# Two-layer encoder with state-space, attention and pooling branches and an MLP

A Trainium2 kernel in Tile, and a series of changes to it. Each change is traced through the code, then its result is given.

The kernel keeps the residual `h` in SBUF as eight 128-row blocks of 272 tokens and runs two layers of normalization, projections, three mixing branches and an MLP. Weight chunks stream through three `raw` slots by SP-queue loads; most are split into a rounded high part and a remainder, and `product` adds three matmuls per block. State-space tables, scans, rotary embedding, attention and pooling are generators that `pump` advances between projections, with their matmuls pinned in program order. Tiles of one tag share a fixed number of slots, and the scheduler inserts the semaphores that order writers, readers and slot reuse.

## The inputs

The reference program's inputs, by name, type and shape:

~~~text
x: float32 [1, 256, 1024]
meta_tokens: float32 [16, 1024]
norm_mix: float32 [2, 1024]
w_in: float32 [2, 1024, 4864]
attn_sink: float32 [2, 8]
ssm_lam_re: float32 [2, 2, 32, 64]
ssm_lam_im: float32 [2, 2, 32, 64]
ssm_log_dt: float32 [2, 2, 32]
ssm_b_re: float32 [2, 2, 32, 64, 16]
ssm_b_im: float32 [2, 2, 32, 64, 16]
ssm_c_re: float32 [2, 2, 32, 16, 64]
ssm_c_im: float32 [2, 2, 32, 16, 64]
ssm_d: float32 [2, 512]
ssm_glu_w: float32 [2, 512, 512]
ssm_glu_b: float32 [2, 512]
pool_w: float32 [2, 4, 128, 128]
pool_scale: float32 [2, 512]
w_branch: float32 [2, 3, 512, 1024]
w_out: float32 [2, 1024, 1024]
norm_mlp: float32 [2, 1024]
w_up: float32 [2, 1024, 4096]
w_down: float32 [2, 4096, 1024]
norm_final: float32 [1024]
~~~

## The kernel

This version passes the check below. Parts that the changes do not touch are left out, as marked.

~~~python
import math
from contextlib import ExitStack
import numpy as np
import concourse.bass as bass
import concourse.tile as tile
from concourse import mybir
from concourse._compat import with_exitstack
F32 = mybir.dt.float32
F32R = mybir.dt.float32r
I32 = mybir.dt.int32
AF = mybir.ActivationFunctionType
ALU = mybir.AluOpType
PSUM = bass.MemoryType.PSUM
DRAM = bass.MemoryType.DRAM
P = 128
D = 1024
KT = 8
NT = 272
NM = 16
DEPTH = 2
G = 32
LG = DEPTH * G
T = 4
C = NT // T
HC = C // 2
EPS = 1e-6
MAGIC = 12582912.0
# ... lines 28 to 33 left out
BOOST = 10.0
STEPS = 0
CAP = 1.0
FLAG = 16
LAGT = 1
# ... lines 39 to 42 left out
LAGP = 3
# ... lines 44 to 47 left out
SLAG = 1
ULAG = 3
LAGH = 2
TAIL = 3
AHEAD = 3
SPLIT = 2
WARM = 5
TB = 5
WINDOWS = (2, 4, 8, 16)
TWO_PI = 6.283185
EXP_C = (0.0013814601844534258, 0.008368715218959944, 0.04166838788830009, 0.1666652064534539,
         0.4999999344869878, 1.0)
SIN_C = (-0.00019517298882327887, 0.008332178145231697, -0.16666654943681816)
COS_C = (2.4438451419793905e-05, -0.0013887367514012659, 0.04166664686640138, -0.5)
C_ID, C_ONE, C_J, C_EDGE, C_MASK, C_MMETA = 0, 128, 256, 291, 355, 899
C_W = 1171
B_B, B_C, B_M, B_COS, B_SIN, B_RHO = 0, 1024, 2304, 2560, 2840, 3120
B_W = 3392
def _r(ap):
    return ap.bitcast(F32R)
@with_exitstack
def encoder(ctx: ExitStack, tc: tile.TileContext, a: dict, out: bass.AP):
    nc = tc.nc
    V, S, PO, SY = nc.vector, nc.scalar, nc.gpsimd, nc.sync
    late = []
    class TE:
        @staticmethod
        def matmul(*args, **kw):
            i = nc.tensor.matmul(*args, **kw)
            return tc.keep_in_program_order(i) if late else i
        @staticmethod
        def transpose(*args, **kw):
            i = nc.tensor.transpose(*args, **kw)
            return tc.keep_in_program_order(i) if late else i
    cp = ctx.enter_context(tc.tile_pool(name="cp", bufs=1))
    wp = ctx.enter_context(tc.tile_pool(name="wp", bufs=1))
    sp = ctx.enter_context(tc.tile_pool(name="sp", bufs=1))
    pm = ctx.enter_context(tc.tile_pool(name="pm", bufs=1, space=PSUM))
    dp = ctx.enter_context(tc.tile_pool(name="dp", bufs=1, space=DRAM))
    h = cp.tile([P, KT, NT], F32, name="h")
    xh = cp.tile([P, KT, NT], F32, name="xh")
    xl = cp.tile([P, KT, NT], F32, name="xl")
    consts = cp.tile([P, C_W], F32, name="consts")
    vecs = cp.tile([P, 76], F32, name="vecs")
    ident = consts[:, C_ID : C_ID + P]
    ones = consts[:, C_ONE : C_ONE + P]
    jtab = consts[:, C_J : C_J + HC + 1]
    def gain(n, k):
        return vecs[:, n * KT + k : n * KT + k + 1]
    def glu_b(l, m):
        return vecs[:, 40 + 4 * l + m : 41 + 4 * l + m]
    def pscale(l, m):
        return vecs[:, 48 + 4 * l + m : 49 + 4 * l + m]
    def slots(i, name):
        return cp.tile([P, 8, NT], F32, tag=f"slots{i}", name=name, bufs=1)
    ys = {}
    def ybuf(b, t):
        return ys[b][:, t, :], ys[b][:, 4 + t, :]
    def mm_tile(name):
        return pm.tile([P, 512], F32, tag="mm", name=name, bufs=3)
    def aux_tile(name):
        return pm.tile([P, 512], F32, tag="aux", name=name, bufs=2)
    def tmp(name):
        return sp.tile([P, NT], F32, tag="tmp", name=name, bufs=TB)
    pin = tc.keep_in_program_order
    chunks = []
    made = {}
    def plan(ap, split=True):
        chunks.append((ap, split))
        return len(chunks) - 1
    WHOLE = {(0, 0), (0, 2)}
    raws = []
    def need(i, pinned=False):
        for j in range(len(raws), min(i + AHEAD + 1, len(chunks))):
            raws.append(wp.tile([P, 8, P], F32, tag="raw", name=f"raw{j}", bufs=3))
            SY.dma_start(raws[j][:, : chunks[j][0].shape[1], :], chunks[j][0])
        for j in range(len(made), min(i + SPLIT + 1, len(chunks))):
            hi, lo = None, raws[j]
            if chunks[j][1]:
                hi = wp.tile([P, 8, P], F32, tag="hi", name=f"hi{j}", bufs=3)
                lo = wp.tile([P, 8, P], F32, tag="lo", name=f"lo{j}", bufs=3)
                S.activation(_r(hi), raws[j], AF.Copy)
                i_ = V.tensor_sub(_r(lo), raws[j], hi)
                if pinned:
                    pin(i_)
            made[j] = (hi, lo)
        if i < 0:
            return None
        hi, lo = made[i]
        return [(hi[:, b, :] if hi is not None else None, lo[:, b, :]) for b in range(8)]
    def whole(i):
        need(i)
        return made[i]
    def first_need(k):
        need(k - SPLIT, pinned=True)
    def product(ps, ws, xs, start=True, stop=True):
        n = len(ws)
        for i, ((wh, wl), (xa, xb)) in enumerate(zip(ws, xs)):
            TE.matmul(ps, _r(wh), _r(xa), start=start and i == 0, stop=False)
            TE.matmul(ps, _r(wh), _r(xb), start=False, stop=False)
            TE.matmul(ps, _r(wl), _r(xa), start=False, stop=stop and i == n - 1)
    ORDER = ((0, 1, 2, 3), (2, 3, 0, 1))
    plans = {}
    for l in range(DEPTH):
        plans[l, "in"] = [plan(a["w_in"][l, m]) for m in (*ORDER[l], *range(4, 11))]
        plans[l, "pool"] = plan(a["pool_w"][l], split=False)
        plans[l, "in"] += [plan(a["w_in"][l, m]) for m in range(11, 14)]
        gg, bb = [], []
        for m in range(4):
            gg += [plan(a["w_in"][l, 14 + 2 * m]), plan(a["w_in"][l, 15 + 2 * m])]
            bb.append(plan(a["w_br"][l, 0, m], split=(l, 0) not in WHOLE))
        plans[l, "g", 0], plans[l, "b", 0] = gg, bb
        plans[l, "g", 1] = [plan(a["w_in"][l, 22 + m]) for m in range(8)]
        gg, bb = [], []
        for m in range(4):
            bb.append(plan(a["w_br"][l, 1, m]))
            gg += [plan(a["w_in"][l, 30 + 2 * m]), plan(a["w_in"][l, 31 + 2 * m])]
        plans[l, "g", 2], plans[l, "b", 1] = gg, bb
        plans[l, "glu"] = [plan(a["glu_w"][l, m]) for m in range(2)]
        plans[l, "b", 2] = [
            plan(a["w_br"][l, 2, m], split=(l, 2) not in WHOLE) for m in range(4)
        ]
        plans[l, "out"] = [plan(a["w_out"][l, m]) for m in range(8)]
        if l == 1:
            plans["mlp"] = [plan(a["w_up"][l, m]) for m in range(LAGH)]
            for m in range(32):
                if m + LAGH < 32:
                    plans["mlp"].append(plan(a["w_up"][l, m + LAGH]))
                plans["mlp"].append(plan(a["w_dt"][m]))
            continue
        for f in range(2):
            plans[l, "up", f] = [plan(a["w_up"][l, 16 * f + m]) for m in range(16)]
            plans[l, "dn", f] = [
                [plan(a["w_dn"][l, m, 2 * f + q]) for q in range(2)] for m in range(8)
            ]
    side = []
    class Side:
        def __init__(self, gen, rate, first=False):
            self.gen, self.rate, self.wait, self.credit = gen, rate, 0, 0.0
            side.insert(0 if first else len(side), self)
        def step(self):
            late.append(1)
            try:
                cost, self.wait = next(self.gen)
                self.credit -= cost
            except StopIteration:
                side.remove(self)
            late.pop()
        def run(self, rate):
            self.wait -= 1
            self.credit = min(self.credit + rate, max(rate, CAP))
            while self in side and self.wait <= 0 and self.credit > 0:
                self.step()
        def finish(self):
            while self in side:
                self.step()
    def pump(boost=0.0):
        for e in list(side):
            e.run(boost or e.rate)
    def first_pumps(after):
        with tc.issue_after(after):
            for _ in range(STEPS):
                pump()
    ssq = cp.tile([P, NT], F32, name="ssq")
    def squares(k, t0):
        hk = h[:, k, t0:]
        if k == 0:
            S.activation(ssq[:, t0:], hk, AF.Square)
        else:
            sq = tmp(f"sq{k}")
            S.activation(sq[:, t0:], hk, AF.Square)
            if k == KT - 1:
                return sq
            V.tensor_add(ssq[:, t0:], ssq[:, t0:], sq[:, t0:])
    def feed(n, k, t0):
        hk = h[:, k, t0:]
        S.activation(_r(xh[:, k, t0:]), hk, AF.Copy, scale=gain(n, k))
        V.scalar_tensor_tensor(
            _r(xl[:, k, t0:]), hk, gain(n, k), xh[:, k, t0:], ALU.mult, ALU.subtract
        )
        return squares(k, t0)
    eps = cp.tile([P, 1], F32, name="eps")
    PO.memset(eps, EPS)
    S.activation(ssq[:, 0:1], eps, AF.Abs_reciprocal_sqrt)
    def stats(name, t0, parts=None):
        parts = parts or [ssq]
        ps = aux_tile(f"ss_{name}")[:, t0:NT]
        for i, p_ in enumerate(parts):
            TE.matmul(ps, ones, p_[:, t0:], start=i == 0, stop=i == len(parts) - 1)
        y = sp.tile([P, NT], F32, tag="rstd", name=f"rstd_{name}", bufs=2)
        x, t = tmp(f"nx_{name}")[:, t0:], tmp(f"nt_{name}")[:, t0:]
        yy = y[:, t0:]
        S.activation(yy, ps, AF.Abs_reciprocal_sqrt, scale=1.0 / D, bias=eps)
        if len(parts) > 2:
            S.activation(x, ps, AF.Copy, scale=1.0 / D, bias=EPS)
        else:
            V.tensor_scalar(x, ps, 1.0 / D, EPS, ALU.mult, ALU.add)
        ia = S.activation(t, yy, AF.Square)
        V.scalar_tensor_tensor(t, t, -0.5, x, ALU.mult, ALU.mult)
        iv = V.scalar_tensor_tensor(yy, t, 1.5, yy, ALU.add, ALU.mult)
        return y, ia.ins, iv.ins
    par = {}
    space = []
    def st(n=1):
        k = next(k for k, (_, o) in enumerate(space) if o + n * G <= _.shape[1])
        t_, o = space[k]
        space[k] = (t_, o + n * G)
        t_ = t_[:, o : o + n * G]
        return t_ if n == 1 else t_.rearrange("p (n g) -> p n g", n=n)
# ... lines 257 to 275 left out
    def twice(c, s, co, so, w):
        V.scalar_tensor_tensor(so, s, 2.0, c, ALU.mult, ALU.mult)
        V.scalar_tensor_tensor(w, s, -2.0, s, ALU.mult, ALU.mult)
        V.tensor_scalar(co, w, 1.0, None, ALU.add)
    lams = {}
    def params_load(l, eng):
        if l == 0:
            space[:] = [(slots(3, "scratch").rearrange("p s n -> p (s n)"), 0)]
        else:
            space[:] = [
                (sp.tile([P, 1024], F32, tag=f"b{i}", name=f"scratch{i}", bufs=1), 0) for i in (1, 2)
            ]
        lams[l] = st(3)
        eng.dma_start(lams[l], a["lam"][l])
    def ssm_params(l):
        if l not in lams:
            params_load(l, SY)
        lam = lams[l]
        lr, li = lam[:, 0], lam[:, 1]
        m5 = st(5)
        mt = m5[:, 1:]
        if not par:
            par.update(
                f4=cp.tile([P, G], F32, name="f4"),
                f=cp.tile([P, 2, G], F32, name="f"),
                f2=cp.tile([P, 2, 8, 2, 4], F32, name="f2"),
                gt=cp.tile([P, 2, 4, 4, 2, 8], F32, name="gt"),
                bz=cp.tile([P, 2, 8, 32], F32, name="bz"),
                ub=cp.tile([P, 2, 4, 2, C], F32, name="ub"),
                rhos=cp.tile([P, DEPTH, G], F32, name="rhos"),
            )
            PO.memset(par["bz"], 0.0)
            PO.memset(par["ub"], 0.0)
        f4, f, f2, gt = par["f4"], par["f"], par["f2"], par["gt"]
        rho = par["rhos"][:, l]
        dt = exp_acc(lam[:, 2])
        yield 3.0, 0
        x, th = st(), st()
# ... lines 314 to 324 left out
        V.tensor_scalar(k, th, 1.0 / (2 * math.pi), MAGIC, ALU.mult, ALU.add)
        V.tensor_scalar(k, k, -MAGIC, None, ALU.add)
        c1 = 6.28125
        c2 = float(np.round((2 * math.pi - c1) * 2**22) / 2**22)
        for c in (c1, c2, 2 * math.pi - c1 - c2):
            V.scalar_tensor_tensor(th, k, -c, th, ALU.mult, ALU.add)
        V.tensor_scalar(f4, th, 4.0 / (2 * math.pi), None, ALU.mult)
        V.tensor_scalar(k, f4, MAGIC, -MAGIC, ALU.add, ALU.add)
        V.tensor_tensor(f4, f4, k, ALU.subtract)
        V.tensor_scalar(th, th, 0.25, None, ALU.mult)
        V.tensor_tensor(z, th, th, ALU.mult)
        V.tensor_scalar(s_, z, SIN_C[0], None, ALU.mult)
# ... lines 337 to 373 left out
        ffd = dp.tile([P, 2, P], F32, name=f"ffd{l}")
# ... lines 375 to 412 left out
    def temp(name):
        return sp.tile([P, 2 * NT], F32, tag="te", name=name, bufs=3)
    prepared = {}
    def prepare(l, q, bun):
# ... lines 417 to 419 left out
        b1 = sp.tile([P, 1024], F32, tag="b1", name=f"b1{nm}", bufs=1)
        b2 = sp.tile([P, 1024], F32, tag="b2", name=f"b2{nm}", bufs=1)
        cc = sp.tile([P, 384], F32, tag="cc", name=f"cc{nm}", bufs=1)
        bc = sp.tile([P, 256], F32, tag="bc", name=f"bc{nm}", bufs=1)
# ... lines 424 to 440 left out
        S.activation(rr, rr, AF.Square)
        S.activation(bun[:, B_COS : B_COS + 280], rr, AF.Copy, scale=-2.0, bias=1.0)
        rho = bun[:, B_RHO : B_RHO + 272].rearrange("p (g j) -> p g j", g=8)
        rh = par["rhos"][:, l, g0 : g0 + 8].unsqueeze(2).to_broadcast([P, 8, HC])
        S.activation(rho, rh, AF.Copy)
        PO.memset(rho[:, :, 0], 0.0)
        yield 1.0, 0
        cv = cc.rearrange("p (x n) -> p x n", n=16)
        cs = bun[:, B_C : B_C + 1280].rearrange("p (c g m) -> p c g m", c=2, g=8)
        cg = bun[:, B_C : B_C + 1280].rearrange("p (x e n) -> p x e n", x=16, e=5)
        S.activation(cg[:, 0:8, 0], cv[:, 0:8], AF.Copy)
        S.activation(cg[:, 8:, 0], cv[:, 8:16], AF.Copy, scale=-1.0)
        ge = [
            gt[:, x, :, q].rearrange("p e c g -> p (c g) e").unsqueeze(3).to_broadcast([P, 16, 4, 16])
            for x in range(2)
        ]
        ce = [cv[:, 8 * x : 8 * x + 16].unsqueeze(2).to_broadcast([P, 16, 4, 16]) for x in range(2)]
        te = bun[:, B_B : B_B + 1024].rearrange("p (x e n) -> p x e n", x=16, e=4)
        o = cg[:, :, 1:]
        V.tensor_tensor(o, ce[0], ge[0], ALU.mult)
        yield 1.2, 0
        V.tensor_tensor(te, ce[1], ge[1], ALU.mult)
        V.tensor_tensor(o, o, te, ALU.subtract)
        yield 2.4, 0
        b1v, b2v = (x.rearrange("p (r c n) -> p r c n", r=4, c=2) for x in (b1, b2))
        bm = bun[:, B_B : B_B + 1024].rearrange("p (r c n) -> p r c n", r=4, c=2)
        bv = bc.rearrange("p (h x n) -> p h x n", h=2, x=8)
        dd = sp.tile([P, 2, 16], F32, tag="dd", name=f"dd{nm}", bufs=1)
        V.tensor_tensor(
            dd, dvec[:, l, q].unsqueeze(2).to_broadcast([P, 2, 16]),
            eye.unsqueeze(1).to_broadcast([P, 2, 16]), ALU.mult,
        )
        td = dp.tile([16, 2, 4, 7, 16], F32, name=f"td{nm}")
        for hb in range(2):
            gs = slice(4 * hb, 4 * hb + 4)
            tq = temp(f"tq{nm}{hb}")
            V.tensor_tensor(
                tq[:, :256].rearrange("p (x y n) -> p x y n", x=2, y=8),
                bv[:, hb].unsqueeze(1).to_broadcast([P, 2, 8, 16]),
                f2[:, :, 2 * q + hb].rearrange("p x c g -> p x (c g)").unsqueeze(3).to_broadcast([P, 2, 8, 16]),
                ALU.mult,
            )
            tv = tq[:, :256].rearrange("p (x c g n) -> p x c g n", x=2, c=2, g=4)
            bt = tq[:, 256:384].rearrange("p (c g n) -> p c g n", c=2, g=4)
            V.tensor_tensor(bt, tv[:, 0], tv[:, 1, ::-1], ALU.add)
            S.activation(bz[:, :, gs, 0:16], bt, AF.Copy)
            c = hb
            te = temp(f"tm{nm}{c}")[:, :512]
            tv = te.rearrange("p (r n) -> p r n", r=4)
            o = bm[:, :, c]
            V.tensor_tensor(o, b1v[:, :, c], b2v[:, :, 0], ALU.mult)
            V.tensor_tensor(tv, b1v[:, :, 1 - c], b2v[:, :, 1], ALU.mult)
            V.tensor_tensor(o, o, tv, ALU.add if c else ALU.subtract)
            yield 2.7, LAGT if hb else 0
        pss = [aux_tile(f"tp{nm}{d}") for d in range(2)]
        for rd in range(2):
            for c in range(2):
                for ct in range(4):
                    g = 4 * rd + ct
                    for d in range(2):
                        r_ = slice(64 * d, 64 * d + 64)
                        TE.matmul(
                            pss[d][32 * ct : 32 * ct + 32, rd * 80 : rd * 80 + 80], bz[r_, c, g], cs[r_, c, g],
                            start=c == 0, stop=c == 1,
                        )
        fw, bw = (x[:, :160].rearrange("p (r e n) -> p r e n", r=2, e=5) for x in pss)
        tz = temp(f"td{nm}")[:, :224].rearrange("p (r e n) -> p r e n", r=2, e=7)
        V.tensor_tensor(dd, bw[:, :, 0], dd, ALU.add)
        S.activation(tz[:, :, 3:7], fw[:, :, 0:4], AF.Copy)
        S.activation(tz[:, :, 0:3], bw[:, :, 2:5], AF.Copy)
        V.tensor_tensor(tz[:, :, 3], tz[:, :, 3], dd, ALU.add)
        for ct in range(4):
            SY.dma_start(td[:, :, ct], tz[32 * ct : 32 * ct + 16])
        yield 0.5, 0
        mv = bun[:, B_M : B_M + 256].rearrange("(b q s) (r n) -> b s q r n", b=2, s=T, r=4)
        tw = td.rearrange("q x (y b) e n -> b q (x y) (e n)", b=2)
        for b in range(2):
            for s in range(T):
                SY.dma_start(mv[b, s], tw[b, :, :, 16 * s : 16 * s + 64])
        prepared[l, q] = True
        yield 0.1, 0
    def bundle(name):
        return sp.tile([P, B_W], F32, tag="bun", name=name, bufs=2)
    bund = dp.tile([2, P, B_W], F32, name="bund")
    dvec = cp.tile([P, DEPTH, 4, 2], F32, name="dvec")
    eye = cp.tile([P, 16], F32, name="eye")
    SY.dma_start(dvec, a["d_vec"])
    SY.dma_start(eye, a["eye"])
    PIECES = ((0, B_C), (B_C, B_M), (B_M, B_W))
    buns = {}
    def prep(l):
        yield from ssm_params(l)
        for q in range(4):
            while l == 0 and q >= 2 and q - 2 not in scanned:
                yield 0.0, 1
            bun = bundle(f"b{l}{q}")
            yield from prepare(l, q, bun)
            if l == 0 or q >= 2:
                buns[l, q] = bun
            else:
                for o, e in PIECES:
                    SY.dma_start(bund[q, :, o:e], bun[:, o:e])
    zt = cp.tile([P, 4, NT], F32, name="zt")
    udram = {}
    scanned = set()
    def scan_quarter(l, q):
        nm = f"{l}_{q}"
        while (l, q) not in udram or (l, q) not in prepared:
            yield 0.0, 1
        if (l, q) in buns:
            bun = buns[l, q]
        else:
            bun = bundle(f"b{l}{q}s")
            for o, e in PIECES:
                SY.dma_start(bun[:, o:e], bund[q, :, o:e])
        u = par["ub"][:, q % 2]
        uv = udram[l, q].rearrange("(b r q) (s c) -> b (q s) r c", r=4, b=2, s=T)
# ... lines 558 to 566 left out
        x = sp.tile([P, 1088], F32, tag="sx", name=f"x{nm}", bufs=1)
        z = sp.tile([P, 1096], F32, tag="sz", name=f"z{nm}", bufs=1)
        xv = x.rearrange("p (t g j) -> p t g j", t=4, g=8)
        zv = z.rearrange("p (t m) -> p t m", t=4)
        runs = (slice(0, 4, 3), slice(1, 3))
        def tab(v, gs, t):
            n = len(range(gs.start, gs.stop, gs.step or 1))
            return v[:, gs, :HC].unsqueeze(1).to_broadcast([P, t, n, HC])
        for hb in range(2):
            ps = pm.tile([P, 1024], F32, tag="ll", name=f"l{nm}{hb}", bufs=1)
# ... lines 577 to 600 left out
        sm = sp.tile([P, 4, 16], F32, tag="sm", name=f"sm{nm}", bufs=1)
# ... lines 602 to 634 left out
        st2 = sp.tile([P, 1088], F32, tag="st2", name=f"st2{nm}", bufs=1)
# ... lines 636 to 657 left out
        yt = sp.tile([P, NT], F32, tag="yt", name=f"yt{nm}", bufs=1)
        S.activation(yt, ps[:, :NT], AF.Copy)
        yd = dp.tile([P, NT], F32, name=f"yd{nm}")
        SY.dma_start(yd, yt)
        yq = sp.tile([P, T, C], F32, tag="yq", name=f"yq{nm}", bufs=1)
# ... lines 663 to 671 left out
    def scans(l):
        scanned.clear()
        for i, q in enumerate(ORDER[l]):
            yield from scan_quarter(l, q)
            if i:
                cold.append(ORDER[l][i - 1])
    def attention(l, kr, qr, vt, waits):
# ... lines 679 to 685 left out
        for gi, (q0, w, mk) in enumerate(groups):
            yps = pm.tile([P, 512], F32, tag="yps", name=f"yps{l}{gi}", bufs=1)
            per = 2 if w == P else 1
            n, hw = 2 * per, per * P
            for tp in range(2 if w == P else 1):
                nm = f"{l}{gi}{tp}"
                sc = sp.tile([P, 4, 4], F32, tag="sc", name=f"sc{nm}", bufs=2)
# ... lines 693 to 699 left out
                for t in range(per):
# ... lines 701 to 716 left out
                    for j in range(2):
                        p_ = sp.tile([P, NT], F32, tag="pp", name=f"p{nm}{j}{t}", bufs=4)
# ... lines 719 to 738 left out
                for i in range(4):
# ... lines 740 to 747 left out
                    if i < 3:
# ... lines 749 to 753 left out
                        pts = sp.tile([P, 512], F32, tag="pts", name=f"pts{nm}{i}", bufs=2)
# ... lines 755 to 760 left out
            yv = yps[:, : 4 * w].rearrange("p (t n) -> p t n", n=w)[:, :, :m]
            S.activation(_r(hi), yv, AF.Copy)
            V.tensor_tensor(_r(lo), yv, hi, ALU.subtract)
            yield 0.6, 0
    def pooling(l, i, u, pw, t0):
# ... lines 766 to 768 left out
        while (1 << n_) < w:
            d1, d2 = (1, 0) if n_ == 0 else (1 << (n_ - 1), 1 << (n_ - 1))
            nlo, nhi = lo + d1, hi - d2
            nx = sp.tile([P, NT + 16], F32, tag="pl", name=f"pl{l}{i}{n_}", bufs=2)
# ... lines 773 to 777 left out
            n_ += 1
        dl = tmp(f"dl{l}{i}")
        uc, sc_ = u[:, 8 : 8 + NT], cur[:, 8 : 8 + NT]
        V.scalar_tensor_tensor(dl, sc_, 1.0 / w, uc, ALU.mult, ALU.subtract)
        eg = consts[:, C_EDGE + 16 * i : C_EDGE + 16 * i + 16]
        de, se, ue = (x.rearrange("p (a e) -> p a e", e=8)[:, :: NT // 8 - 1] for x in (dl, sc_, uc))
        V.tensor_tensor(de, se, eg.rearrange("p (a e) -> p a e", e=8), ALU.mult)
        V.tensor_tensor(de, de, ue, ALU.subtract)
        yield 0.6 + 0.35 * n_, LAGP
        ps = aux_tile(f"pps{l}{i}")[:, : NT - t0]
        TE.matmul(ps, pw[i][1], dl[:, t0:], start=True, stop=True)
        hi_, lo_ = ybuf(0, i)
        if (l, 0) in WHOLE:
            S.activation(hi_[:, t0:], ps, AF.Copy, scale=pscale(l, i))
        else:
            S.activation(_r(hi_[:, t0:]), ps, AF.Copy, scale=pscale(l, i))
            V.scalar_tensor_tensor(
                _r(lo_[:, t0:]), ps, pscale(l, i), hi_[:, t0:], ALU.mult, ALU.subtract
            )
        yield 0.4, 0
    with tc.high_priority():
        params_load(0, S)
        for k in range(4):
            SY.dma_start(h[:, 2 * k : 2 * k + 2, :], a["h0"][:, 2 * k : 2 * k + 2, :])
        S.dma_start(consts[:, C_ONE : C_ONE + P], a["consts"][:, C_ONE : C_ONE + P])
        S.dma_start(vecs, a["vecs"])
        warm = slots(1, "warm")
        PO.memset(warm[:, 0], 1.0)
        ps = aux_tile("warm_ps")
        for _ in range(WARM):
            TE.matmul(ps[:, :NT], warm[:, 0, :P], warm[:, 0], start=True, stop=True)
        parts = []
        sqs = slots(4, "sqs")
        for k in range(KT):
            if k == 1:
                V.tensor_tensor(sqs[:, k], h[:, k], h[:, k], ALU.mult)
            else:
                S.activation(sqs[:, k], h[:, k], AF.Square)
            parts.append(sqs[:, k])
        rstd, ia, iv = stats("m0", 0, parts)
    S.dma_start(consts[:, :C_ONE], a["consts"][:, :C_ONE])
    S.dma_start(consts[:, C_J:], a["consts"][:, C_J:])
    ctx.enter_context(tc.issue_after(ia))
    def first(k):
        xn = tmp(f"xn{k}")
        pin(V.tensor_tensor(xn, h[:, k], rstd, ALU.mult))
        S.activation(_r(xh[:, k]), xn, AF.Copy, scale=gain(0, k))
        return xn
    def second(k, xn):
        pin(V.scalar_tensor_tensor(_r(xl[:, k]), xn, gain(0, k), xh[:, k], ALU.mult, ALU.subtract))
    with tc.issue_after(iv):
        for k in range(0, KT, 2):
            xn = first(k), first(k + 1)
            if k < 6:
                first_need(k // 2)
            second(k, xn[0])
            second(k + 1, xn[1])
    Side(prep(0), PREP0)
    pump(BOOST)
    first_pumps(iv)
    for l in range(DEPTH):
        t0 = 0 if l == 0 else NM
        N = NT - t0
        xs = [(xh[:, k, :], xl[:, k, :]) for k in range(KT)]
        xc = [(xh[:, k, t0:], xl[:, k, t0:]) for k in range(KT)]
        if l == 0:
            rstd = None
        def scaled(o, ps):
            if rstd is None:
                S.activation(o, ps, AF.Copy)
            else:
                r = rstd[:, NT - ps.shape[1] :] if len(ps.shape) == 2 else rstd.rearrange(
                    "p (c s) -> p s c", s=T)
                V.tensor_tensor(o, ps, r, ALU.mult)
        def proj(i, full=True, name=""):
            ps = mm_tile(f"pj{name}{l}")
            n = NT if full else N
            ws, x_ = need(i), xs if full else xc
            product(ps[:, :n], ws[:4], x_[:4], stop=False)
            pump()
            product(ps[:, :n], ws[4:], x_[4:], start=False)
            return ps[:, :n]
        def evac_u(q, ps):
            ue = tmp(f"ue{l}{q}").rearrange("p (s c) -> p s c", s=T)
            scaled(ue[:, ::-1], ps.rearrange("p (c s) -> p s c", s=T))
            ud = dp.tile([P, NT], F32, name=f"ud{l}{q}")
            S.dma_start(ud, ue.rearrange("p s c -> p (s c)"))
            udram[l, q] = ud
        held = []
        for i, q in enumerate(ORDER[l]):
            ps = proj(plans[l, "in"][i], name=f"u{q}")
            if l and i < 2:
                if i == 0:
                    rstd_l = stats(f"m{l}", 0, [ssq, sq7])[0]
                keep = tmp(f"uk{l}{q}")
                S.activation(keep, ps, AF.Copy)
                held.append((q, keep))
                if i == 1:
                    rstd = rstd_l
                    for e in held:
                        evac_u(*e)
            else:
                evac_u(q, ps)
            if i == 0:
                Side(scans(l), (SCAN0, SCAN1)[l])
            pump()
        qk = slots(2, f"qk{l}")
        crs, srs, ve = qk[:, 5], qk[:, 6], qk[:, 7]
        SY.dma_start(qk[:, 5:7], a["rope"])
        if rstd is not None:
            V.tensor_tensor(crs, crs, rstd, ALU.mult)
            V.tensor_tensor(srs, srs, rstd, ALU.mult)
        def rope(ps, o, c0, name):
            n = NT - c0
            xe = tmp(f"xe{name}")[:, :n]
            for p0 in range(0, P, 32):
                S.activation(xe[p0 : p0 + 32], ps[p0 ^ 32 : (p0 ^ 32) + 32], AF.Copy)
            V.tensor_tensor(o[:, c0:], ps, crs[:, c0:], ALU.mult)
            yield 0.4, 1
            V.tensor_tensor(xe, xe, srs[:, c0:], ALU.mult)
            V.tensor_tensor(o[:, c0:], o[:, c0:], xe, ALU.add)
            yield 0.7, 0
        vt = sp.tile([P, 3, P], F32, tag="vt", name=f"vt{l}", bufs=1)
        def values(ps):
            scaled(ve, ps)
            yield 0.1, 1
            vp = aux_tile(f"vp{l}")
            for i, (k0, kn) in enumerate(((0, P), (P, P), (2 * P, NM))):
                TE.transpose(vp[:kn, i * P : (i + 1) * P], ve[:, k0 : k0 + kn], ident)
            S.activation(vt[:, 0:2].rearrange("p i n -> p (i n)"), vp[:, : 2 * P], AF.Copy)
            S.activation(vt[:NM, 2], vp[:NM, 2 * P : 3 * P], AF.Copy)
            yield 0.1, 0
        kr = qk[:, 4, :]
        qr = [qk[:, t, :] for t in range(4)]
        ys[1] = slots(1, f"ya{l}")
        waits = []
        def urgent(gen):
            e = Side(gen, 5.0, True)
            waits.append(e)
            e.step()
            e.wait += 1
            return e
        urgent(rope(proj(plans[l, "in"][4], name="k"), kr, 0, f"k{l}"))
        pump()
        urgent(values(proj(plans[l, "in"][5], name="v")))
        pump()
        for t in range(4):
            urgent(rope(proj(plans[l, "in"][6 + t], full=False, name=f"q{t}"), qr[t], t0, f"q{l}{t}"))
            pump()
        side_att = Side(attention(l, kr, qr, vt, list(waits)), (ATT0, ATT1)[l])
        pw = None
        ys[0] = slots(0, f"yp{l}")
        pools = []
        for i in range(4):
            ps = proj(plans[l, "in"][10 + i], name=f"p{i}")
            pw = pw or need(plans[l, "pool"])
            u = sp.tile([P, NT + 16], F32, tag="pu", name=f"pu{l}{i}", bufs=2)
            PO.memset(u[:, 0:8], 0.0)
            PO.memset(u[:, NT + 8 :], 0.0)
            scaled(u[:, 8 : 8 + NT], ps)
            pools.append(urgent(pooling(l, i, u, pw, t0)))
            pump()
        gates = slots(3, f"gates{l}")
        acc = slots(4, f"acc{l}")
        def gate(b, m):
            ps = proj(plans[l, "g", b][m], full=False, name=f"g{b}{m}")
            g = gates[:, m, t0:]
            if rstd is None:
                S.activation(g, ps, AF.Tanh, scale=0.5)
            else:
                V.tensor_tensor(g, ps, rstd[:, t0:], ALU.mult)
                S.activation(g, g, AF.Tanh, scale=0.5)
            pump()
        def branch(b, m2):
            ws = need(plans[l, "b", b][m2])
            for i in range(2):
                m = 2 * m2 + i
                ps = mm_tile(f"br{l}{b}{m}")[:, :N]
                yy = [tuple(y[:, t0:] for y in ybuf(b, t)) for t in range(4)]
                if (l, b) in WHOLE:
                    for t in range(4):
                        TE.matmul(ps, ws[4 * i + t][1], yy[t][0], start=t == 0, stop=t == 3)
                else:
                    product(ps, ws[4 * i : 4 * i + 4], yy)
# ... lines 962 to 978 left out
        def split_z(q):
            S.activation(_r(zs[:, q, t0:]), zt[:, q, t0:], AF.Copy)
            V.tensor_sub(_r(zs[:, 4 + q, t0:]), zt[:, q, t0:], zs[:, q, t0:])
# ... lines 982 to 999 left out
        for m2 in range(2):
            gw = need(plans[l, "glu"][m2])
            for i in range(2):
# ... lines 1003 to 1006 left out
                hb = sp.tile([P, 1], F32, tag="hb", name=f"hb{l}{m}", bufs=2)
# ... lines 1008 to 1034 left out
        rq = sp.tile([P, NT], F32, tag="rq", name=f"rq{l}", bufs=1)
# ... lines 1036 to 1079 left out
    H = P
# ... lines 1081 to 1085 left out
    two = pm.tile([P, 1024], F32, tag="ll", name="acc0", bufs=1)
    accs = [
        [two[:, :512], two[:, 512:]],
        [pm.tile([P, 512], F32, tag="yps", name="acc1", bufs=1), aux_tile("acc2")],
    ]
    def tok(x, b):
        return x[:, NM + H * b : NM + H * b + H]
    def small(name):
        return sp.tile([P, 2], F32, tag="sml", name=name, bufs=12)
    def rsqrt(name, x):
        w = x.shape[1]
        m_, y, t, z = (small(f"{name}{i}")[:, :w] for i in range(4))
        S.activation(y, x, AF.Abs_reciprocal_sqrt, scale=1.0 / D, bias=eps)
        V.tensor_scalar(m_, x, 1.0 / D, EPS, ALU.mult, ALU.add)
        V.tensor_tensor(t, y, y, ALU.mult)
        V.scalar_tensor_tensor(t, t, -0.5, m_, ALU.mult, ALU.mult)
        V.scalar_tensor_tensor(z, t, 1.5, y, ALU.add, ALU.mult)
        return z
    def turned(g):
        b, c = g // 2, g % 2
        ps = mm_tile(f"hT{g}")
        for i in range(4):
            TE.transpose(ps[:, i * P : (i + 1) * P], tok(h[:, 4 * c + i], b), ident)
        S.activation(hT[:, b, 512 * c : 512 * c + 512], ps, AF.Copy)
    stream = iter(plans["mlp"])
    hid = []
    def up(m):
        ps = mm_tile(f"up1{m}")[:, :N]
        product(ps, need(next(stream)), xc)
        re, sq = tmp(f"re1{m}")[:, t0:], tmp(f"rs1{m}")[:, t0:]
        hi, lo = (r[:, m % 8, t0:] for r in ring)
        S.activation(re, ps, AF.Relu)
        S.activation(sq, re, AF.Square)
        S.activation(_r(hi), re, AF.Square)
        V.tensor_tensor(_r(lo), sq, hi, ALU.subtract)
        hid.append(tuple(r[:, m % 8] for r in ring))
    def down(m, ws, b, c):
        (wh, wl), (hi, lo) = ws, hid[m]
        o = accs[b][c]
        for i, (x, w) in enumerate(((hi, wh), (lo, wh), (hi, wl))):
            TE.matmul(
                o, _r(tok(x, b)), _r(w[:, 4 * c : 4 * c + 4].rearrange("p m n -> p (m n)")),
                start=m == 0 and i == 0, stop=m == 31 and i == 2,
            )
# ... lines 1130 to 1191 left out
def _pack(w):
    k, m = w.shape
    return w.reshape(k // P, P, m // P, P).transpose(2, 1, 0, 3)
def _layout(i):
    f = {k: np.asarray(v) for k, v in i.items()}
    L = DEPTH
# ... lines 1198 to 1220 left out
    o["w_dn"] = np.stack([
        _pack(f["w_down"][l]).reshape(8, P, 4, 8, P).transpose(0, 2, 1, 3, 4) for l in range(L - 1)])
    o["w_dt"] = f["w_down"][L - 1].reshape(32, P, 8, P)
    o["gfin"] = f["norm_final"].reshape(1, D)
    o["glu_w"] = np.stack([
        _pack(f["ssm_glu_w"][l][chan][:, chan]).reshape(2, 2, P, 4, P).transpose(0, 2, 1, 3, 4).reshape(2, P, 8, P)
        for l in range(L)])
    o["pool_w"] = f["pool_w"].transpose(0, 2, 1, 3)
    v = []
    for n in (f["norm_mix"][0], f["norm_mlp"][0], f["norm_mix"][1], f["norm_mlp"][1], f["norm_final"]):
        v.append(n.reshape(KT, P).T)
    for n in (f["ssm_glu_b"][:, chan], f["pool_scale"]):
        v += [n[l].reshape(4, P).T for l in range(L)]
    v += [np.broadcast_to(f["attn_sink"][l][None], (P, 8)) for l in range(L)]
    v += [np.repeat(f["attn_sink"][l].reshape(2, 4), 32, axis=1).T for l in range(L)]
    o["vecs"] = np.concatenate(v, axis=1)
    ld = np.broadcast_to(f["ssm_log_dt"][..., None], f["ssm_lam_re"].shape)
    lam = np.stack([f["ssm_lam_re"], f["ssm_lam_im"], ld])
    o["lam"] = lam.transpose(1, 2, 4, 0, 3).reshape(L, P, 3, G)
    b = np.stack([f["ssm_b_re"], f["ssm_b_im"]])
    b = b.reshape(2, L, 2, 4, 4, 2, 64, 16)
    o["b_row"] = b.transpose(1, 3, 5, 7, 4, 0, 2, 6).reshape(L, 4, 2, 16, 1024)
    bc = b.reshape(2, L, 2, 4, 2, 4, 64, 16)
    o["b_col"] = bc.transpose(1, 3, 2, 6, 4, 0, 5, 7).reshape(L, 4, P, 256)
    c = np.stack([f["ssm_c_re"], f["ssm_c_im"], f["ssm_c_re"]])
    c = c.reshape(3, L, 2, 4, 8, 16, 64)
    o["c_col"] = c.transpose(1, 3, 2, 6, 0, 4, 5).reshape(L, 4, P, 384)
    d = f["ssm_d"].reshape(L, 4, 2, 4, 16).transpose(3, 4, 0, 1, 2)
    o["d_vec"] = np.concatenate([d, np.zeros_like(d)], axis=1).reshape(P, L, 4, 2)
    o["eye"] = np.tile(np.eye(32, 16, dtype=np.float32), (4, 1))
    return {k: np.ascontiguousarray(x, dtype=x.dtype) for k, x in o.items()}
def build(arrays):
    import concourse.bacc as _bacc
    nc = _bacc.Bacc("TRN2", target_bir_lowering=False, num_devices=1)
    args = {}
    for name, x in arrays.items():
        args[name] = nc.dram_tensor(
            f"in_{name}_dram", x.shape, mybir.dt.from_np(x.dtype), kind="ExternalInput"
        ).ap()
    out = nc.dram_tensor("out_0_dram", (NT - NM, D), F32, kind="ExternalOutput").ap()
    with tile.TileContext(nc) as tc:
        encoder(tc, args, out)
    return nc
def kernel(**inputs):
    from concourse.bass_utils import run_bass_kernel_spmd as _run
    arrays = _layout(inputs)
    nc = build(arrays)
    r = _run(nc, [{f"in_{k}_dram": x for k, x in arrays.items()}], core_ids=[0])
    got = r.results[0]["out_0_dram"]
    return np.ascontiguousarray(got.reshape(1, NT - NM, D))
~~~

## The check

Each version is built for the chip and then run in the instruction-level simulator with its race detector on. The run must end, and the outputs must be finite and agree with the reference within bounds. A version can fail by a data race (a PSUM bank conflict among them), a semaphore race, a deadlock, NaN or inf, wrong values, a read of memory that it has not written, or a refusal by the build. The simulator fills memory that was never written with NaN and refuses most reads of bytes that still belong to an earlier tile. Tile gives a tile its slot at its first write; tiles of one tag take their slots in the order in which the code first writes them, while other ready work may be reordered; a deadlock over slots is found when the kernel is built.

## Change 1, to the kernel above

~~~diff
--- before.py
+++ after.py
@@ -300,7 +300,7 @@
                 f=cp.tile([P, 2, G], F32, name="f"),
                 f2=cp.tile([P, 2, 8, 2, 4], F32, name="f2"),
                 gt=cp.tile([P, 2, 4, 4, 2, 8], F32, name="gt"),
-                bz=cp.tile([P, 2, 8, 32], F32, name="bz"),
+                bz=cp.tile([P, 2, 8, 16], F32, name="bz"),
                 ub=cp.tile([P, 2, 4, 2, C], F32, name="ub"),
                 rhos=cp.tile([P, DEPTH, G], F32, name="rhos"),
             )
@@ -470,7 +470,7 @@
             dd, dvec[:, l, q].unsqueeze(2).to_broadcast([P, 2, 16]),
             eye.unsqueeze(1).to_broadcast([P, 2, 16]), ALU.mult,
         )
-        td = dp.tile([16, 2, 4, 7, 16], F32, name=f"td{nm}")
+        td = dp.tile([P, 2, 7, 16], F32, name=f"td{nm}")
         for hb in range(2):
             gs = slice(4 * hb, 4 * hb + 4)
             tq = temp(f"tq{nm}{hb}")
@@ -483,7 +483,7 @@
             tv = tq[:, :256].rearrange("p (x c g n) -> p x c g n", x=2, c=2, g=4)
             bt = tq[:, 256:384].rearrange("p (c g n) -> p c g n", c=2, g=4)
             V.tensor_tensor(bt, tv[:, 0], tv[:, 1, ::-1], ALU.add)
-            S.activation(bz[:, :, gs, 0:16], bt, AF.Copy)
+            S.activation(bz[:, :, gs], bt, AF.Copy)
             c = hb
             te = temp(f"tm{nm}{c}")[:, :512]
             tv = te.rearrange("p (r n) -> p r n", r=4)
@@ -500,7 +500,7 @@
                     for d in range(2):
                         r_ = slice(64 * d, 64 * d + 64)
                         TE.matmul(
-                            pss[d][32 * ct : 32 * ct + 32, rd * 80 : rd * 80 + 80], bz[r_, c, g], cs[r_, c, g],
+                            pss[d][32 * ct : 32 * ct + 16, rd * 80 : rd * 80 + 80], bz[r_, c, g], cs[r_, c, g],
                             start=c == 0, stop=c == 1,
                         )
         fw, bw = (x[:, :160].rearrange("p (r e n) -> p r e n", r=2, e=5) for x in pss)
@@ -509,14 +509,14 @@
         S.activation(tz[:, :, 3:7], fw[:, :, 0:4], AF.Copy)
         S.activation(tz[:, :, 0:3], bw[:, :, 2:5], AF.Copy)
         V.tensor_tensor(tz[:, :, 3], tz[:, :, 3], dd, ALU.add)
-        for ct in range(4):
-            SY.dma_start(td[:, :, ct], tz[32 * ct : 32 * ct + 16])
+        SY.dma_start(td, tz)
         yield 0.5, 0
-        mv = bun[:, B_M : B_M + 256].rearrange("(b q s) (r n) -> b s q r n", b=2, s=T, r=4)
-        tw = td.rearrange("q x (y b) e n -> b q (x y) (e n)", b=2)
+        mv = bun[:, B_M : B_M + 256].rearrange("(b s q) (x y n) -> b s q x y n", b=2, s=T, x=2, y=2)
+        tw = td.rearrange("(y b q) x e n -> b q x y (e n)", y=2, b=2)
         for b in range(2):
             for s in range(T):
-                SY.dma_start(mv[b, s], tw[b, :, :, 16 * s : 16 * s + 64])
+                for y in range(2):
+                    SY.dma_start(mv[b, s, :, :, y], tw[b, 0:16, :, y, 16 * s : 16 * s + 64])
         prepared[l, q] = True
         yield 0.1, 0
     def bundle(name):
@@ -1246,7 +1246,7 @@
     c = c.reshape(3, L, 2, 4, 8, 16, 64)
     o["c_col"] = c.transpose(1, 3, 2, 6, 0, 4, 5).reshape(L, 4, P, 384)
     d = f["ssm_d"].reshape(L, 4, 2, 4, 16).transpose(3, 4, 0, 1, 2)
-    o["d_vec"] = np.concatenate([d, np.zeros_like(d)], axis=1).reshape(P, L, 4, 2)
+    o["d_vec"] = np.concatenate([d, 0 * d], axis=1).reshape(P, L, 4, 2)
     o["eye"] = np.tile(np.eye(32, 16, dtype=np.float32), (4, 1))
     return {k: np.ascontiguousarray(x, dtype=x.dtype) for k, x in o.items()}
 def build(arrays):
~~~

The change narrows `bz` to sixteen columns, so the matmuls fill sixteen of every 32 partitions of `pss`, and sends `tz` through one full-height `td` into a regrouped `mv`. Two things are to be checked: whether every partition of `pss` that `fw` and `bw` read has been written, and whether the row order `(b s q)` of `mv` agrees with the row order in which `scan_quarter` loads `u`.

With `bz` at sixteen columns, the matmuls write `pss[d][32 * ct : 32 * ct + 16, rd * 80 : rd * 80 + 80]`: partitions 0–15, 32–47, 64–79 and 96–111, which is 64 of 128. `fw` and `bw` are views `x[:, :160]` over all 128, and `S.activation(tz[:, :, 3:7], fw[:, :, 0:4], AF.Copy)` reads `pss[0]` without a partition slice. Tag `aux` has two slots, and `warm_ps` and the `ss_` tile of `stats("m0", 0, parts)` took both before `prep(0)` began. Sixteen partitions of every quadrant of `pss[0]` therefore still belong to an earlier `aux` tile, and the read of `fw` is refused.

`uv` has the rows `b (q s) r c`, row 64b + 4q + s; the new `mv` puts the same entry at 64b + 16s + q. That mismatch is a second fault, but wrong values show only when outputs are compared, after the refused read. On a chip the stale rows alone would do no harm, because `tw[b, 0:16, :, y, 16 * s : 16 * s + 64]` selects written rows only.

Verdict: it reads memory that it has not written, or goes out of bounds.

Result: the version read memory that it had not written, or went out of bounds.

~~~text
RuntimeError: Attempt to read data for psum tensor tp0_00_911 (id: 25) accessed memory that's potentially conflicting with
  - pps00_875 (line 109, id: 23)
~~~

## Change 2, to the kernel above

~~~diff
--- before.py
+++ after.py
@@ -300,7 +300,7 @@
                 f=cp.tile([P, 2, G], F32, name="f"),
                 f2=cp.tile([P, 2, 8, 2, 4], F32, name="f2"),
                 gt=cp.tile([P, 2, 4, 4, 2, 8], F32, name="gt"),
-                bz=cp.tile([P, 2, 8, 32], F32, name="bz"),
+                bz=cp.tile([P, 2, 8, 48], F32, name="bz"),
                 ub=cp.tile([P, 2, 4, 2, C], F32, name="ub"),
                 rhos=cp.tile([P, DEPTH, G], F32, name="rhos"),
             )
@@ -465,12 +465,12 @@
         b1v, b2v = (x.rearrange("p (r c n) -> p r c n", r=4, c=2) for x in (b1, b2))
         bm = bun[:, B_B : B_B + 1024].rearrange("p (r c n) -> p r c n", r=4, c=2)
         bv = bc.rearrange("p (h x n) -> p h x n", h=2, x=8)
-        dd = sp.tile([P, 2, 16], F32, tag="dd", name=f"dd{nm}", bufs=1)
+        dd = sp.tile([16, 8, 16], F32, tag="dd", name=f"dd{nm}", bufs=1)
         V.tensor_tensor(
-            dd, dvec[:, l, q].unsqueeze(2).to_broadcast([P, 2, 16]),
-            eye.unsqueeze(1).to_broadcast([P, 2, 16]), ALU.mult,
+            dd, dvec[:, l * G + g0 : l * G + g0 + 8].unsqueeze(2).to_broadcast([16, 8, 16]),
+            ident[0:16, 0:16].unsqueeze(1).to_broadcast([16, 8, 16]), ALU.mult,
         )
-        td = dp.tile([16, 2, 4, 7, 16], F32, name=f"td{nm}")
+        td = dp.tile([16, 8, 7, 16], F32, name=f"td{nm}")
         for hb in range(2):
             gs = slice(4 * hb, 4 * hb + 4)
             tq = temp(f"tq{nm}{hb}")
@@ -483,7 +483,8 @@
             tv = tq[:, :256].rearrange("p (x c g n) -> p x c g n", x=2, c=2, g=4)
             bt = tq[:, 256:384].rearrange("p (c g n) -> p c g n", c=2, g=4)
             V.tensor_tensor(bt, tv[:, 0], tv[:, 1, ::-1], ALU.add)
-            S.activation(bz[:, :, gs, 0:16], bt, AF.Copy)
+            S.activation(bz[0:64, :, gs, 0:16], bt[0:64], AF.Copy)
+            S.activation(bz[64:, :, gs, 32:48], bt[64:], AF.Copy)
             c = hb
             te = temp(f"tm{nm}{c}")[:, :512]
             tv = te.rearrange("p (r n) -> p r n", r=4)
@@ -492,28 +493,28 @@
             V.tensor_tensor(tv, b1v[:, :, 1 - c], b2v[:, :, 1], ALU.mult)
             V.tensor_tensor(o, o, tv, ALU.add if c else ALU.subtract)
             yield 2.7, LAGT if hb else 0
-        pss = [aux_tile(f"tp{nm}{d}") for d in range(2)]
-        for rd in range(2):
+        ps = aux_tile(f"tp{nm}")
+        for gl in range(4):
             for c in range(2):
-                for ct in range(4):
-                    g = 4 * rd + ct
-                    for d in range(2):
-                        r_ = slice(64 * d, 64 * d + 64)
-                        TE.matmul(
-                            pss[d][32 * ct : 32 * ct + 32, rd * 80 : rd * 80 + 80], bz[r_, c, g], cs[r_, c, g],
-                            start=c == 0, stop=c == 1,
-                        )
-        fw, bw = (x[:, :160].rearrange("p (r e n) -> p r e n", r=2, e=5) for x in pss)
-        tz = temp(f"td{nm}")[:, :224].rearrange("p (r e n) -> p r e n", r=2, e=7)
-        V.tensor_tensor(dd, bw[:, :, 0], dd, ALU.add)
-        S.activation(tz[:, :, 3:7], fw[:, :, 0:4], AF.Copy)
-        S.activation(tz[:, :, 0:3], bw[:, :, 2:5], AF.Copy)
-        V.tensor_tensor(tz[:, :, 3], tz[:, :, 3], dd, ALU.add)
-        for ct in range(4):
-            SY.dma_start(td[:, :, ct], tz[32 * ct : 32 * ct + 16])
+                for hb in range(2):
+                    g = 4 * hb + gl
+                    TE.matmul(
+                        ps[64 * hb : 64 * hb + 48, gl * 80 : gl * 80 + 80], bz[:, c, g, :], cs[:, c, g, :],
+                        start=c == 0, stop=c == 1,
+                    )
+        pv = ps[:, :320].rearrange("p (g e n) -> p g e n", g=4, e=5)
+        for hb in range(2):
+            gs = slice(4 * hb, 4 * hb + 4)
+            fw, bw = pv[64 * hb : 64 * hb + 16], pv[64 * hb + 32 : 64 * hb + 48]
+            tz = temp(f"td{nm}{hb}")[0:16, :448].rearrange("p (g e n) -> p g e n", g=4, e=7)
+            S.activation(tz[:, :, 3:7], fw[:, :, 0:4], AF.Copy)
+            S.activation(tz[:, :, 0:3], bw[:, :, 2:5], AF.Copy)
+            V.tensor_tensor(dd[:, gs], bw[:, :, 0], dd[:, gs], ALU.add)
+            V.tensor_tensor(tz[:, :, 3], tz[:, :, 3], dd[:, gs], ALU.add)
+            SY.dma_start(td[:, gs], tz)
         yield 0.5, 0
         mv = bun[:, B_M : B_M + 256].rearrange("(b q s) (r n) -> b s q r n", b=2, s=T, r=4)
-        tw = td.rearrange("q x (y b) e n -> b q (x y) (e n)", b=2)
+        tw = td.rearrange("q (r b) e n -> b q r (e n)", b=2)
         for b in range(2):
             for s in range(T):
                 SY.dma_start(mv[b, s], tw[b, :, :, 16 * s : 16 * s + 64])
@@ -522,10 +523,8 @@
     def bundle(name):
         return sp.tile([P, B_W], F32, tag="bun", name=name, bufs=2)
     bund = dp.tile([2, P, B_W], F32, name="bund")
-    dvec = cp.tile([P, DEPTH, 4, 2], F32, name="dvec")
-    eye = cp.tile([P, 16], F32, name="eye")
+    dvec = cp.tile([16, LG], F32, name="dvec")
     SY.dma_start(dvec, a["d_vec"])
-    SY.dma_start(eye, a["eye"])
     PIECES = ((0, B_C), (B_C, B_M), (B_M, B_W))
     buns = {}
     def prep(l):
@@ -1245,9 +1244,7 @@
     c = np.stack([f["ssm_c_re"], f["ssm_c_im"], f["ssm_c_re"]])
     c = c.reshape(3, L, 2, 4, 8, 16, 64)
     o["c_col"] = c.transpose(1, 3, 2, 6, 0, 4, 5).reshape(L, 4, P, 384)
-    d = f["ssm_d"].reshape(L, 4, 2, 4, 16).transpose(3, 4, 0, 1, 2)
-    o["d_vec"] = np.concatenate([d, np.zeros_like(d)], axis=1).reshape(P, L, 4, 2)
-    o["eye"] = np.tile(np.eye(32, 16, dtype=np.float32), (4, 1))
+    o["d_vec"] = f["ssm_d"].reshape(L, G, 16).transpose(2, 0, 1).reshape(16, LG)
     return {k: np.ascontiguousarray(x, dtype=x.dtype) for k, x in o.items()}
 def build(arrays):
     import concourse.bacc as _bacc
~~~

The change computes both directions of the `td` table in one 128-row matmul per step, with a 48-column `bz`, one PSUM tile and a 16-partition `dd`. Two things are to be checked: whether the columns of `bz` outside each direction's half hold zero whenever a matmul reads them, and whether no `start` in the shared bank of `ps` clears a sum still open in the same quadrants.

`PO.memset(par["bz"], 0.0)` runs once, when `par` is filled, over all 2 × 8 × 48 columns. After it, the copies write only `bz[0:64, :, gs, 0:16]` and `bz[64:, :, gs, 32:48]`, the same ranges in every quarter and layer. Columns 16–47 of partitions 0–63 and columns 0–31 of partitions 64–127 stay zero. A contraction over 128 partitions thus leaves one direction in output rows 0–15, zeros in 16–31 and the other direction in 32–47, which are the rows that `fw` and `bw` take.

Each `gl` issues c = 0 for both `hb`, then c = 1 for both, pinned because `late` is set inside a side's step. A 48-row output covers two quadrants: 0 and 1 for `hb` 0, 2 and 3 for `hb` 1. The Trainium skill's page "PSUM — Partial Sum Buffer" limits what a first matmul clears to the bank in the quadrants it writes, and to bits, not data. The start of `hb` 1 spares `hb` 0, and the next `gl` starts after the previous c = 1, so no open sum is cleared.

Verdict: it passes the check.

Result: the version passed the check.

## Change 3, on top of change 2

~~~diff
--- before.py
+++ after.py
@@ -51,6 +51,7 @@
 TAIL = 3
 AHEAD = 3
 SPLIT = 2
+FIRST = 4
 WARM = 5
 TB = 5
 WINDOWS = (2, 4, 8, 16)
@@ -149,8 +150,9 @@
     ORDER = ((0, 1, 2, 3), (2, 3, 0, 1))
     plans = {}
     for l in range(DEPTH):
-        plans[l, "in"] = [plan(a["w_in"][l, m]) for m in (*ORDER[l], *range(4, 11))]
-        plans[l, "pool"] = plan(a["pool_w"][l], split=False)
+        plans[l, "in"] = [
+            plan(a["w_in"][l, m], split=l > 0 or i >= FIRST) for i, m in enumerate((*ORDER[l], *range(4, 11)))
+        ]
         plans[l, "in"] += [plan(a["w_in"][l, m]) for m in range(11, 14)]
         gg, bb = [], []
         for m in range(4):
@@ -784,7 +786,7 @@
         V.tensor_tensor(de, de, ue, ALU.subtract)
         yield 0.6 + 0.35 * n_, LAGP
         ps = aux_tile(f"pps{l}{i}")[:, : NT - t0]
-        TE.matmul(ps, pw[i][1], dl[:, t0:], start=True, stop=True)
+        TE.matmul(ps, pw[:, i], dl[:, t0:], start=True, stop=True)
         hi_, lo_ = ybuf(0, i)
         if (l, 0) in WHOLE:
             S.activation(hi_[:, t0:], ps, AF.Copy, scale=pscale(l, i))
@@ -807,40 +809,36 @@
             TE.matmul(ps[:, :NT], warm[:, 0, :P], warm[:, 0], start=True, stop=True)
         parts = []
         sqs = slots(4, "sqs")
+        need(-1)
         for k in range(KT):
             if k == 1:
                 V.tensor_tensor(sqs[:, k], h[:, k], h[:, k], ALU.mult)
             else:
                 S.activation(sqs[:, k], h[:, k], AF.Square)
             parts.append(sqs[:, k])
-        rstd, ia, iv = stats("m0", 0, parts)
+        gx = slots(0, "gx")
+        for k in range(KT):
+            S.activation(gx[:, k], h[:, k], AF.Copy, scale=gain(0, k))
+        rstd0, ia, iv = stats("m0", 0, parts)
     S.dma_start(consts[:, :C_ONE], a["consts"][:, :C_ONE])
     S.dma_start(consts[:, C_J:], a["consts"][:, C_J:])
-    ctx.enter_context(tc.issue_after(ia))
-    def first(k):
-        xn = tmp(f"xn{k}")
-        pin(V.tensor_tensor(xn, h[:, k], rstd, ALU.mult))
-        S.activation(_r(xh[:, k]), xn, AF.Copy, scale=gain(0, k))
-        return xn
-    def second(k, xn):
-        pin(V.scalar_tensor_tensor(_r(xl[:, k]), xn, gain(0, k), xh[:, k], ALU.mult, ALU.subtract))
-    with tc.issue_after(iv):
-        for k in range(0, KT, 2):
-            xn = first(k), first(k + 1)
-            if k < 6:
-                first_need(k // 2)
-            second(k, xn[0])
-            second(k + 1, xn[1])
+    def normed():
+        for k in range(KT):
+            xn = tmp(f"xn{k}")
+            V.tensor_tensor(xn, gx[:, k], rstd0, ALU.mult)
+            S.activation(_r(xh[:, k]), xn, AF.Copy)
+            V.tensor_sub(_r(xl[:, k]), xn, xh[:, k])
+            yield
+    steps = normed()
     Side(prep(0), PREP0)
     pump(BOOST)
-    first_pumps(iv)
     for l in range(DEPTH):
         t0 = 0 if l == 0 else NM
         N = NT - t0
         xs = [(xh[:, k, :], xl[:, k, :]) for k in range(KT)]
         xc = [(xh[:, k, t0:], xl[:, k, t0:]) for k in range(KT)]
         if l == 0:
-            rstd = None
+            rstd = rstd0
         def scaled(o, ps):
             if rstd is None:
                 S.activation(o, ps, AF.Copy)
@@ -852,6 +850,15 @@
             ps = mm_tile(f"pj{name}{l}")
             n = NT if full else N
             ws, x_ = need(i), xs if full else xc
+            if ws[0][0] is None:
+                for k in range(KT):
+                    TE.matmul(ps[:, :n], ws[k][1], gx[:, k], start=k == 0, stop=k == KT - 1)
+                    if k % 4 == 3:
+                        next(steps, None)
+                        next(steps, None)
+                        if k == 3:
+                            pump()
+                return ps[:, :n]
             product(ps[:, :n], ws[:4], x_[:4], stop=False)
             pump()
             product(ps[:, :n], ws[4:], x_[4:], start=False)
@@ -880,6 +887,8 @@
             if i == 0:
                 Side(scans(l), (SCAN0, SCAN1)[l])
             pump()
+        if l == 0:
+            rstd = None
         qk = slots(2, f"qk{l}")
         crs, srs, ve = qk[:, 5], qk[:, 6], qk[:, 7]
         SY.dma_start(qk[:, 5:7], a["rope"])
@@ -924,12 +933,12 @@
             urgent(rope(proj(plans[l, "in"][6 + t], full=False, name=f"q{t}"), qr[t], t0, f"q{l}{t}"))
             pump()
         side_att = Side(attention(l, kr, qr, vt, list(waits)), (ATT0, ATT1)[l])
-        pw = None
+        pw = slots(4, f"pw{l}").rearrange("p s n -> p (s n)")[:, : 4 * P].rearrange("p (i n) -> p i n", i=4)
+        SY.dma_start(pw, a["pool_w"][l])
         ys[0] = slots(0, f"yp{l}")
         pools = []
         for i in range(4):
             ps = proj(plans[l, "in"][10 + i], name=f"p{i}")
-            pw = pw or need(plans[l, "pool"])
             u = sp.tile([P, NT + 16], F32, tag="pu", name=f"pu{l}{i}", bufs=2)
             PO.memset(u[:, 0:8], 0.0)
             PO.memset(u[:, NT + 8 :], 0.0)
~~~

The change runs layer 0's first four projections on unsplit weights and unnormalized `gx`, applies `rstd0` at evacuation, interleaves `normed`, and loads `pw` into `slots(4)`. Two things are to be checked: whether the three `raw` slots can turn over while unsplit chunks are held until their matmuls, and whether `gx` and `pw` are last read before the next tiles of `slots(0)` and `slots(4)` are written.

`need(-1)` loads `raw0` to `raw2`, and each later `need(i)` adds the load of chunk i + 3. Chunks 0–3 are unsplit, so chunk i is released by the eight matmuls of projection i. These read that chunk and `gx`, and write a slot of tag `mm` that `evac_u` frees using `rstd0`; none needs chunk i + 3. Chunk 4, the first split one, is split in `need(2)` from the slot that projection 1 frees. The three slots turn over.

`gx` is read by projections 0–3 and by `normed`, whose eight steps go four per projection and end in projection 1, before the `k` projection first reads `xh` and `xl`. `yp0` is first written in `pooling`, from projection 10 onward, and nothing that reads `gx` needs it. In layer 0 `pw` takes the slot of `sqs`, already consumed by the `stats` matmuls; in layer 1 it waits for a layer 0 tile of that tag, whose readers come earlier in the code and do not need it. Its last readers, `TE.matmul(ps, pw[:, i], dl[:, t0:], start=True, stop=True)`, take `pw` and `dl`, nothing from `acc`, whose first write waits for their release.

Verdict: it passes the check.

Result: the version passed the check.

## Change 4, to the kernel above

~~~diff
--- before.py
+++ after.py
@@ -304,7 +304,6 @@
                 ub=cp.tile([P, 2, 4, 2, C], F32, name="ub"),
                 rhos=cp.tile([P, DEPTH, G], F32, name="rhos"),
             )
-            PO.memset(par["bz"], 0.0)
             PO.memset(par["ub"], 0.0)
         f4, f, f2, gt = par["f4"], par["f"], par["f2"], par["gt"]
         rho = par["rhos"][:, l]
~~~

The change removes the `PO.memset` that sets all of `bz` to zero when the tiles of `par` are created, and keeps the one for `ub`. Two things are to be checked: whether every column of `bz` that the matmuls into `pss` read is written by another instruction first, and whether the `pss` rows produced from columns 16 to 31 hold values that their readers may take.

With the memset gone, `bz` is written by `S.activation(bz[:, :, gs, 0:16], bt, AF.Copy)`, groups 0–3 for `hb` 0 and 4–7 for `hb` 1. That fills 2 × 8 × 16 = 256 of the 512 floats in each partition. The matmuls into `pss` pass `bz[r_, c, g]` with no slice on the last axis, so each loads 32 columns, of which 16–31 have no writer. Already the first matmul of the first `prepare`, with g, c and d all 0, reads 16 unwritten columns on partitions 0–63, and the simulator refuses it.

A matmul computes `lhsT.T @ rhs` (the Trainium skill, "TensorE: Matmul & The Clock Gate"), so column j of `bz` reaches only row j of its 32-row block. Rows 16–31 go partition by partition into `dd` and `tz`, and `SY.dma_start(td[:, :, ct], tz[32 * ct : 32 * ct + 16])` leaves them behind. On a chip those values would not reach the output; only the rule against reading unwritten memory is broken, at the matmul, before any reader of `pss` runs.

Verdict: it reads memory that it has not written, or goes out of bounds.

Result: the version read memory that it had not written, or went out of bounds.

~~~text
RuntimeError: Attempt to read data for sbuf tensor bz_184 (id: 44) accessed memory that's partially uninitialized
~~~
